# A change to a kernel

A Trainium2 kernel in raw Bass. Each change is traced through the code before it is run; then its result is given, and at the end why.

## The inputs

From the reference program:

~~~python
D_MODEL = 1024
BATCH = 1
SEQ = 512
DEPTH = 2
N_MIXERS = 2
N_LAYERS_A = (DEPTH + 1) // 2
N_LAYERS_B = DEPTH // 2
A_CHUNK = 128
A_D_FFN = 4 * D_MODEL
A_WIDTH = A_D_FFN // 2
A_GROUPS = 8
A_GROUP_DIM = A_WIDTH // A_GROUPS
B_HEAD_DIM = 64
B_HEADS = D_MODEL // (2 * B_HEAD_DIM)
B_V_DIM = 2 * B_HEAD_DIM
Q_BLOCK = 128
REL_BUCKETS = 32
REL_MAX_DISTANCE = 128
FFN_DIM = ((8 * D_MODEL // 3 + 127) // 128) * 128
CONV_WIDTH = 3
DEEPNORM_ALPHA = (2 * DEPTH) ** 0.25
DEEPNORM_BETA = (8 * DEPTH) ** -0.25
LN_EPS = 1e-5
kernel_name = "hybrid_gmlp_diffattn_convffn_deepnorm"
_drawn_inputs = setup_inputs
def setup_inputs(seed: int = 0) -> dict:
    key = jax.random.key(seed)
    ks = jax.random.split(key, 20)
    nrm = jax.random.normal
    f32 = jnp.float32
    x = nrm(ks[0], (BATCH, SEQ, D_MODEL), f32)
    positions = jnp.broadcast_to(jnp.arange(SEQ, dtype=jnp.int32)[None], (BATCH, SEQ))
    rel_bias_table = 0.5 * nrm(ks[1], (REL_BUCKETS, B_HEADS), f32)
    a_w_in = nrm(ks[2], (N_LAYERS_A, D_MODEL, A_D_FFN), f32) * D_MODEL ** -0.5
    a_norm_g = 1.0 + 0.02 * nrm(ks[3], (N_LAYERS_A, A_WIDTH), f32)
    a_norm_b = 0.02 * nrm(ks[4], (N_LAYERS_A, A_WIDTH), f32)
    a_w_s = nrm(ks[5], (N_LAYERS_A, A_GROUPS, A_CHUNK, A_CHUNK), f32) * A_CHUNK ** -0.5
    a_b_s = 1.0 + 0.1 * nrm(ks[6], (N_LAYERS_A, A_GROUPS, A_CHUNK), f32)
    a_w_out = nrm(ks[7], (N_LAYERS_A, A_WIDTH, D_MODEL), f32) * (A_WIDTH ** -0.5 * DEEPNORM_BETA)
    b_w_qkv = nrm(ks[8], (N_LAYERS_B, D_MODEL, 3 * D_MODEL), f32) * D_MODEL ** -0.5
    b_lambda = 0.1 * nrm(ks[9], (N_LAYERS_B, 4, B_HEAD_DIM), f32)
    b_subln_g = 1.0 + 0.02 * nrm(ks[10], (N_LAYERS_B, B_V_DIM), f32)
    b_w_out = nrm(ks[11], (N_LAYERS_B, B_HEADS * B_V_DIM, D_MODEL), f32) * (D_MODEL ** -0.5 * DEEPNORM_BETA)
    f_w_in = nrm(ks[12], (DEPTH, D_MODEL, 2 * FFN_DIM), f32) * D_MODEL ** -0.5
    f_conv_w = nrm(ks[13], (DEPTH, CONV_WIDTH, FFN_DIM), f32) * CONV_WIDTH ** -0.5
    f_conv_b = 0.02 * nrm(ks[14], (DEPTH, FFN_DIM), f32)
    f_w_down = nrm(ks[15], (DEPTH, FFN_DIM, D_MODEL), f32) * (FFN_DIM ** -0.5 * DEEPNORM_BETA)
    ln_g = 1.0 + 0.02 * nrm(ks[16], (DEPTH, 2, D_MODEL), f32)
    ln_b = 0.02 * nrm(ks[17], (DEPTH, 2, D_MODEL), f32)
    return {"x": x, "positions": positions, "rel_bias_table": rel_bias_table,
            "a_w_in": a_w_in, "a_norm_g": a_norm_g, "a_norm_b": a_norm_b,
            "a_w_s": a_w_s, "a_b_s": a_b_s, "a_w_out": a_w_out,
            "b_w_qkv": b_w_qkv, "b_lambda": b_lambda, "b_subln_g": b_subln_g,
            "b_w_out": b_w_out, "f_w_in": f_w_in, "f_conv_w": f_conv_w,
            "f_conv_b": f_conv_b, "f_w_down": f_w_down, "ln_g": ln_g, "ln_b": ln_b}
def setup_inputs(seed=0):
    import zlib
    import numpy as np
    out = dict(_drawn_inputs(seed))
    spreads = {}
    factors = {'a_norm_g': 32.455,
     'a_norm_b': 32.93,
     'b_lambda': 8.0,
     'b_subln_g': 22.298,
     'f_conv_b': 8.0,
     'a_b_s': 3.555}
    for name, (base, spread) in spreads.items():
        noise = np.random.default_rng([zlib.crc32(name.encode()), seed]).standard_normal(out[name].shape)
        drawn = base * np.exp(spread * noise) if base else spread * noise
        out[name] = __import__('jax').numpy.asarray(drawn.astype(out[name].dtype))
    for name, factor in factors.items():
        out[name] = (out[name] * factor).astype(out[name].dtype)
    return out
~~~

## The kernel

This version passes the check below. Parts that the changes do not touch are left out, as marked.

~~~python
import math
from contextlib import ExitStack
import concourse.bass as bass
from concourse import mybir
P = 128
NB = 512
UC = 2048
F32 = mybir.dt.float32
F32R = mybir.dt.float32r
I32 = mybir.dt.int32
ALU = mybir.AluOpType
ACT = mybir.ActivationFunctionType
AX = mybir.AxisListType
LN_EPS = 1e-5
FAR = 3.0e9
STARTS = [0, 1, 2, 3, 4, 5, 6, 7, 8, 12, 16, 23, 32, 46, 64, 91]
def bucket_bounds():
    half = len(STARTS)
    low, high = [0.0] * (2 * half), [0.0] * (2 * half)
    for b in range(half):
        last = STARTS[b + 1] - 1 if b + 1 < half else FAR
        low[b], high[b] = -float(last), -float(STARTS[b])
        low[half + b], high[half + b] = float(STARTS[b]), float(last)
    low[half] = high[half] = 0.5
    return list(zip(low, high))
def encoder_kernel(nc, x, positions, rel_bias_table, a_w_in, a_norm_g, a_norm_b, a_w_s, a_b_s,
                   a_w_out, b_w_qkv, b_lambda, b_subln_g, b_w_out, f_w_in, f_conv_w, f_conv_b,
                   f_w_down, ln_g, ln_b, bounds, out):
    S, D = x.shape[1], x.shape[2]
    TB = S // P
    KD = D // P
# ... lines 32 to 45 left out
    U_AU = U_AV + WIDTH * KD // UC
    U_AO = U_AU + WIDTH * KD // UC
    U_F = [U_AO + MA * D // UC, 0]
    U_D = [U_F[0] + 2 * FF * KD // UC, 0]
# ... lines 50 to 54 left out
    U_BO = U_V67 + 1
    U_F[1] = U_BO + D * KD // UC
    U_D[1] = U_F[1] + 2 * FF * KD // UC
    U_END = U_D[1] + FB * D // UC
    N_AV, N_AU = U_AU - U_AV, U_AO - U_AU
    frev = nc.dram_tensor("bias_by_distance", (H, SPAN), F32).ap()
    bias_dram = nc.dram_tensor("bias_by_query_key", (H, S, S), F32).ap()
    KB = 1024
    base = (nc.sbuf_base + 63) // 64 * 64
# ... lines 64 to 71 stand in the diff
    R_S = 96 * KB
    s_hi = at("s_hi", R_S, [P, 2, 2, S], F32R)
    s_lo = at("s_lo", R_S + 8 * KB, [P, 2, 2, S], F32R)
    ln_bc = at("ln_bc", 112 * KB, [P, 2, D])
    R_U = 120 * KB
    ws_raw = at("ws_raw", R_S, [P, GROUPS, P])
    conv_raw = at("conv_raw", R_S + 4 * KB, [NCP * FB, DEPTH, P])
    lam_bc = at("lam_bc", R_S + 5 * KB, [P, 4, HD])
    lam_pr = at("lam_pr", R_S + 6 * KB, [P, 2, HD])
# ... lines 81 to 106 left out
    qk_lo = at("qk_lo", R_S + 8 * KB, [P, 2, 2, S], F32R)
    x_hi = at("x_hi", R_U + 48 * KB, [P, UC], F32R)
    x_lo = at("x_lo", R_U + 56 * KB, [P, UC], F32R)
    y_hi = at("y_hi", R_U + 64 * KB, [P, UC], F32R)
    y_lo = at("y_lo", R_U + 72 * KB, [P, UC], F32R)
    sx_hi = at("sx_hi", R_U + 80 * KB, [P, 2, S], F32R)
    sx_lo = at("sx_lo", R_U + 44 * KB, [P, 2, S], F32R)
    w_sum = at("w_sum", 80 * KB, [P, 2, UC])
    more_hi = [at(f"more_hi{k}", R_U + (72 + 2 * k) * KB, [P, NB], F32R) for k in range(3)]
# ... lines 116 to 123 stand in the diff
    one_hot = at("one_hot", R_U + 64 * KB, [NBK, SPAN])
    one_hot_r = at("one_hot_r", R_U + 64 * KB, [NBK, SPAN], F32R)
    by_dist = at("by_dist", R_U + 68 * KB, [H, SPAN])
    g_acc = at("g_acc", R_U + 60 * KB, [P, H // 2, S])
    g_tab = at("g_tab", R_U + 72 * KB, [P, NBK, 2 + H])
    key_pos = at("key_pos", R_U + 76 * KB, [P, S], I32)
    not_row = at("not_row", R_U + 80 * KB, [1, S], I32)
    step_row = at("step_row", R_U + 82 * KB, [1, S], I32)
    g_reli = at("g_reli", R_U + 80 * KB, [P, S], I32)
# ... lines 133 to 175 left out
    with ExitStack() as ctx:
        bank = [ctx.enter_context(nc.psum_tensor(f"bank{b}", [P, NB], F32)) for b in range(8)]
        def sem(name):
            return ctx.enter_context(nc.semaphore(name))
        w_landed = [sem("w_landed0"), sem("w_landed1")]
        w_piece = [sem(f"w_piece{c}") for c in range(6)]
        piece_hi, piece_lo = sem("piece_hi"), sem("piece_lo")
        w_hi_done, w_lo_done, w_used = sem("w_hi_done"), sem("w_lo_done"), sem("w_used")
        s_hi_done, s_lo_done = sem("s_hi_done"), sem("s_lo_done")
        x_landed = [sem(f"x_landed{n}") for n in range(2 * TB)]
        acc_done, sums_done, stats_done, mean_done = sem("acc_done"), sem("sums_done"), sem("stats_done"), sem("mean_done")
        var_done, rstd_done, centred, rows_ready = sem("var_done"), sem("rstd_done"), sem("centred"), sem("rows_ready")
        turned, xt_hi_done, xt_lo_done = sem("turned"), sem("xt_hi_done"), sem("xt_lo_done")
        ln_landed, out_stored, tail_ready = sem("ln_landed"), sem("out_stored"), sem("tail_ready")
        setup_landed, pos_landed, norm_landed = sem("setup_landed"), sem("pos_landed"), sem("norm_landed")
        pool_init, ident_done, ones_made = sem("pool_init"), sem("ident_done"), sem("ones_made")
        set_pe, set_act, set_dve = sem("set_pe"), sem("set_act"), sem("set_dve")
        lam_step, dist_step, flag_done, tab_done = sem("lam_step"), sem("dist_step"), sem("flag_done"), sem("tab_done")
        v_mm, v_act, v_stats, v_mean, v_var, v_rstd = (sem("v_mm"), sem("v_act"), sem("v_stats"), sem("v_mean"),
                                                       sem("v_var"), sem("v_rstd"))
        v_scaled, v_gain, v_ready, vs_hi_done, vs_lo_done = (sem("v_scaled"), sem("v_gain"), sem("v_ready"),
                                                             sem("vs_hi_done"), sem("vs_lo_done"))
        y_half = sem("y_half")
        u_mm, mix_mm, u_act, y_biased, y_done = sem("u_mm"), sem("mix_mm"), sem("u_act"), sem("y_biased"), sem("y_done")
        gate_mm, up_mm, tap_mid, tap_left, tap_right, gelu_done, act_done = (
            sem("gate_mm"), sem("up_mm"), sem("tap_mid"), sem("tap_left"), sem("tap_right"), sem("gelu_done"),
            sem("act_done"))
        sum_done, cell_hi_done, cell_lo_done = sem("sum_done"), sem("cell_hi_done"), sem("cell_lo_done")
# ... lines 204 to 209 stand in the diff
        rs_done, c1_done, p0_done, mixp_done = sem("rs_done"), sem("c1_done"), sem("p0_done"), sem("mixp_done")
        at_mm, at_hi_done, at_lo_done = sem("at_mm"), sem("at_hi_done"), sem("at_lo_done")
        pv_mm, sq_hi_done, sq_lo_done, ms_mm, ln_done, rs_o_done, o_done = (
            sem("pv_mm"), sem("sq_hi_done"), sem("sq_lo_done"), sem("ms_mm"), sem("ln_done"), sem("rs_o_done"),
            sem("o_done"))
        by_dist_stored, bias_stored, general_stored = sem("by_dist_stored"), sem("bias_stored"), sem("general_stored")
        bias_landed = [sem(f"bias_landed{t}") for t in range(TB)]
        g_step, bias_made = sem("g_step"), sem("bias_made")
# ... lines 218 to 230 left out
        def hi_of(u):
# ... lines 232 to 234 left out
            if u + 1 in AFTER_OUT or u == U_QK0:
                return x_hi[:, :]
# ... lines 237 to 239 left out
        def lo_of(u):
# ... lines 241 to 243 left out
            if u + 1 in AFTER_OUT or u == U_QK0:
                return x_lo[:, :]
# ... lines 246 to 248 left out
        A11, A12, S1, S2, S4, S3, A22 = range(7)
        T1, T2, T3, T4 = range(4)
        M1, M2, M6, M7, M5, M3, M4 = range(7)
        PLAIN = 2
        NV = FB // 2 - PLAIN
        def cell_hi(par, m):
            return w_hi[:, par, NB * m:NB * m + NB] if m < 4 else more_hi[m - 4][:, :]
        def cell_lo(par, m):
            return w_lo[:, par, NB * m:NB * m + NB] if m < 4 else more_lo[m - 4][:, :]
        def cell_sum(par, m):
            return w_sum[:, par, NB * m:NB * m + NB] if m < 4 else more_sum[m - 4][:, :]
        def as_cell(ap):
            return ap.rearrange("p (k n) -> p k n", n=P)
        def raw_cell(par, b, a):
# ... lines 263 to 270 stand in the diff
        def count(l, per, v, n, i=None):
            return per * (NV * l + v) + n + (0 if i is None else i * per)
        def rows_of(u0, j):
            if u0 + j == U_BO + 3:
                return at_hi[:, 0:2, :], at_hi[:, 2:4, :]
            if u0 + j + 1 in AFTER_OUT:
                return sx_hi[:, :, :], sx_lo[:, :, :]
            return s_hi[:, j % 2, :, :], s_lo[:, j % 2, :, :]
        def row_count(e, t):
# ... lines 280 to 284 left out
        def mix_part(j, half):
            return bank[4 + 2 * j + half][:, :].rearrange("p (c n) -> p c n", c=2)
# ... lines 287 to 289 left out
        def _(sp):
            def load_unit(u, src, i=None, step=0, dst=None):
                if u >= 2:
                    sp.wait_ge(w_lo_done, u - 1 + (i * step if step else 0))
                to = w_raw[:, u % 2, :] if dst is None else dst
                sp.dma_start(to, src).then_inc(w_landed[u % 2], 16)
            def cols(w, c, n, k0=0, nk=KD):
# ... lines 297 to 317 left out
            def load_tokens_side(w, c0, u0, n, done=0):
                for g in range(done // 2, n // 2):
                    for j in range(2):
                        u = u0 + 2 * g + j
                        load_unit(u, cols(w, c0 + NB * g, NB, KD // 2 * j, KD // 2), dst=raw(u, NB))
# ... lines 323 to 351 left out
            def load_qk(h):
                u = qk_unit(h)
                sp.wait_ge(w_lo_done, u - 1)
                to = w_raw[:, u % 2, :].rearrange("p (k c n) -> p k c n", c=2, n=P)
                for c in range(2):
                    sp.dma_start(to[:, :, c, :], wq[:, :, c, h * P:h * P + P]).then_inc(w_landed[u % 2], 16)
# ... lines 358 to 391 left out
        def _(act_e):
            def weights(u, i=None, step=0, per=16):
# ... lines 394 to 399 left out
                elif u == U_QK0:
                    act_e.wait_ge(w_used, U_BV)
                elif u in AFTER_OUT or u - 1 in AFTER_OUT:
                    act_e.wait_ge(w_used, u - 3)
                elif u >= 2 and u + 1 not in AFTER_OUT and u + 2 not in AFTER_OUT:
                    act_e.wait_ge(w_used, u - 1 + more(step))
                act_e.copy(hi_of(u), w_raw[:, u % 2, :]).then_inc(w_hi_done, 1)
            def split_rows(e, t):
                act_e.wait_ge(turned, row_count(e, t))
                for h in range(2):
                    ins = act_e.copy(xt_hi[:, 4 * h:4 * h + 4, t * P:t * P + P],
# ... lines 411 to 415 left out
            def stationary(src, used, k, ready, count, i=None, step=0, to=None):
                more = (lambda m: i * m) if step else (lambda m: 0)
                act_e.wait_ge(ready, count)
                if used is not None:
                    act_e.wait_ge(w_used, used + more(step))
                act_e.copy(s_hi[:, k % 2, :, :] if to is None else to, src[:, bass.ds(i * (2 * step) + 2 * k, 2), :] if step else
                           src[:, 2 * k:2 * k + 2, :]).then_inc(s_hi_done, 1)
            def outward(src, u0, n, ready, count):
                def body(j, i=None, step=0):
                    weights(u0 + j + 1, i, step)
                    stationary(src, u0 + j, j + 1, ready, count, i, step)
# ... lines 427 to 434 left out
                stationary(src, None, n - 1, ready, count, to=rows_of(u0, n - 1)[0])
# ... lines 436 to 438 left out
            def piece(p):
                u, c, n = PIECES[p]
                act_e.wait_ge(w_piece[p], 16)
                ins = act_e.copy(w_hi[:, u, c * n:c * n + n], w_raw[:, u, c * n:c * n + n])
                ins.then_inc(w_hi_done if p in (3, 5) else piece_hi, 1)
            def x_half(t, h):
                act_e.wait_ge(turned, TB * h + t + 1)
                act_e.copy(xt_hi[:, 4 * h:4 * h + 4, t * P:t * P + P],
# ... lines 447 to 465 left out
            for h in range(2):
                ins = act_e.copy(wst[:, 4 * h:4 * h + 4, 0, :], bank[6 + h][:, :].rearrange("p (k n) -> p k n", n=P))
# ... lines 468 to 477 left out
            def v_split(m, i=None):
# ... lines 479 to 483 left out
                act_e.copy(gate_rows(m)[0].rearrange("p t n -> p (t n)"), src).then_inc(vs_hi_done, 1)
            def gate_unit(k, i=None, last=False):
# ... lines 486 to 489 left out
                if last:
# ... lines 491 to 501 left out
            gate_unit(N_AU - 1, last=True)
            outward(vy, U_AO, U_F[0] - U_AO, y_done, MA)
            def ffn(l):
# ... lines 505 to 507 left out
                def weights_at(u, i=None):
                    act_e.wait_ge(w_landed[u % 2], landed_count(u) + (0 if i is None else i * 16))
                    act_e.wait_ge(w_used, u - 1 + (0 if i is None else i * 2))
                    act_e.copy(w_hi[:, u % 2, :], w_raw[:, u % 2, :]).then_inc(w_hi_done, 1)
# ... lines 512 to 519 left out
                def group(g):
# ... lines 521 to 529 left out
                    if g:
                        combined((T3, T4))
# ... lines 532 to 534 left out
                    if g == 0:
                        combined((T1, T2))
                def combined(ks):
                    for k in ks:
                        act_e.wait_ge(comb_done, 4 * l + k + 1)
                        act_e.copy(comb_hi[k][:, :, :], comb[k][:, :, :]).then_inc(comb_hi_done, 1)
                def pair(v, i=None):
                    u = u0 + 2 * (PLAIN + v) + 1
                    par = u % 2
                    f = 2 * (PLAIN + v) + (0 if i is None else i * 2)
                    act_e.wait_ge(w_landed[par], landed_count(u) + (0 if i is None else i * 16))
                    act_e.wait_ge(w_used, u - 1 + (0 if i is None else i * 2))
                    for m, k in ((A11, 0), (A12, 1)):
                        act_e.copy(as_cell(cell_hi(par, m)), raw_cell(par, 0, k)).then_inc(cell_hi_done, 1)
                    for n, m in enumerate((S1, S2, S4, S3)):
                        act_e.wait_ge(sum_done, count(l, 4, v, n + 1, i))
                        act_e.copy(cell_hi(par, m), cell_sum(par, m)).then_inc(cell_hi_done, 1)
                    act_e.copy(as_cell(cell_hi(par, A22)), raw_cell(par, 1, 1)).then_inc(w_hi_done, 1)
# ... lines 553 to 559 stand in the diff
                    for j in range(2):
                        gelu(f + j, j)
                for g in range(PLAIN):
                    group(g)
                pair(0)
                with act_e.Fori(0, NV - 2) as i:
                    pair(1, i)
                pair(NV - 1)
                outward(act, U_D[l], (U_BV if l == 0 else U_END) - U_D[l], act_done, f0 + FB)
# ... lines 569 to 572 left out
            def values_hi(n):
                act_e.wait_ge(bv_mm, n + 1)
                if n < TB:
                    act_e.copy(val_hi[:, 0:H // 2, n, :],
                               bank[n][:, :].rearrange("p (k n) -> p k n", n=P)).then_inc(bv_hi_done, 1)
                else:
                    h, t = H // 2 + (n - TB) // 2 * 2, (n - TB) % 2 * 2
                    act_e.copy(val_hi[:, h:h + 2, t:t + 2, :].rearrange("p h t n -> p t h n"),
# ... lines 581 to 593 left out
            def probs_hi(h, k):
# ... lines 595 to 599 left out
                act_e.copy(at_hi[:, k, :], bank[5 + k % 2][:, :]).then_inc(at_hi_done, 1)
# ... lines 601 to 673 left out
            stationary(o_t, None, 3, o_done, H, to=rows_of(U_BO, 3)[0])
# ... lines 675 to 683 left out
        def _(dve):
# ... lines 685 to 689 left out
            def split_rows(e, t):
                dve.wait_ge(xt_hi_done, row_count(e, t))
                for h in range(2):
                    ins = dve.tensor_tensor(xt_lo[:, 4 * h:4 * h + 4, t * P:t * P + P],
                                            bank[2 * t + h][:, :].rearrange("p (k n) -> p k n", n=P),
                                            xt_hi[:, 4 * h:4 * h + 4, t * P:t * P + P], ALU.subtract)
                ins.then_inc(xt_lo_done, 1)
            def stationary(src, n, k, i=None, step=0, to=None):
                hi, lo = (s_hi[:, k % 2, :, :], s_lo[:, k % 2, :, :]) if to is None else to
                dyn = i * step if step else 0
                dve.wait_ge(s_hi_done, n + 1 + dyn)
                dve.tensor_tensor(lo, src[:, bass.ds(i * (2 * step) + 2 * k, 2), :] if step else
                                  src[:, 2 * k:2 * k + 2, :], hi, ALU.subtract).then_inc(s_lo_done, 1)
            def add_half(n, t, h):
                k = TB * n + t
                dve.wait_ge(acc_done, 2 * k + h + 1)
                half = x_tok[:, t, NB * h:NB * h + NB]
                dve.scalar_tensor_tensor(out=half, in0=half, scalar=ALPHA, in1=bank[2 * t + h][:, :],
                                         op0=ALU.mult, op1=ALU.add).then_inc(sums_done, 1)
# ... lines 709 to 711 left out
            def moments(n, t):
# ... lines 713 to 716 left out
                dve.tensor_scalar(r_ve[:, t:t + 1], r_mv[:, t, 1:2], LN_EPS, None, ALU.add).then_inc(var_done, 1)
# ... lines 718 to 729 left out
            def scale(n, t, cols=slice(0, D), nth=1):
# ... lines 731 to 733 left out
                return dve.scalar_tensor_tensor(out=x_tok[:, t, cols], in0=x_tok[:, t, cols], scalar=r_rs[:, t:t + 1],
                                                in1=ln_bc[:, 1, cols], op0=ALU.mult, op1=ALU.add)
# ... lines 736 to 759 left out
            def outward(src, u0, n, s0):
# ... lines 761 to 771 left out
                stationary(src, s0 + n - 1, n - 1, to=rows_of(u0, n - 1))
# ... lines 773 to 781 left out
            def x_half(t, h):
                dve.wait_ge(xt_hi_done, TB * h + t + 1)
                dve.tensor_tensor(xt_lo[:, 4 * h:4 * h + 4, t * P:t * P + P],
                                  bank[4 + t][:, :].rearrange("p (k n) -> p k n", n=P),
                                  xt_hi[:, 4 * h:4 * h + 4, t * P:t * P + P], ALU.subtract).then_inc(xt_lo_done, 1)
# ... lines 787 to 820 left out
            dve.tensor_tensor(step_row[:, 0:S - 1], key_pos[0:1, 1:S], not_row[:, 0:S - 1], ALU.add).then_inc(dist_step, 1)
# ... lines 822 to 825 left out
            dve.tensor_reduce(lam_s[:, :], lam_pr[:, :, :], AX.X, ALU.add).then_inc(lam_step, 1)
# ... lines 827 to 832 left out
            dve.tensor_scalar(neg_lam[:, :], lam_d[:, :], -LAMBDA_INIT, None, ALU.add).then_inc(lam_step, 1)
# ... lines 834 to 849 left out
            dve.tensor_scalar(v_ve[:, :], v_mv[:, :, 1], LN_EPS, None, ALU.add).then_inc(v_var, 1)
# ... lines 851 to 859 left out
            def v_block(m, i=None):
# ... lines 861 to 868 left out
                dve.tensor_tensor(v3, v3, row(1), ALU.add).then_inc(v_ready, 1)
            def v_lo(m, i=None):
# ... lines 871 to 873 left out
                hi, lo = gate_rows(m)
                dve.tensor_tensor(lo.rearrange("p t n -> p (t n)"), blk, hi.rearrange("p t n -> p (t n)"),
                                  ALU.subtract).then_inc(vs_lo_done, 1)
            def biased(k, i=None):
                dyn = 0 if i is None else i * 4
                for j in range(2):
# ... lines 880 to 884 left out
                    for half in range(2):
                        part = mix_part(j, half)
                        rows = ty[:, j, 2 * P * half:2 * P * half + 2 * P].rearrange("p (t n) -> p t n", n=P)
                        dve.tensor_tensor(rows, part[:, 0, :].rearrange("p (t n) -> p t n", n=P),
                                          b[:, 2 * half:2 * half + 2, :], ALU.add).then_inc(y_half, 1)
                    for half in range(2):
                        part = mix_part(j, half)
                        rows = ty[:, j, 2 * P * half:2 * P * half + 2 * P]
                        dve.wait_ge(y_half, 2 * m + 1 + half + dyn * 2)
                        ins = dve.tensor_tensor(rows, rows, part[:, 1, :], ALU.add)
# ... lines 895 to 934 left out
            def ffn(l):
                u0, f0 = U_F[l], FB * l
                def left(f, j):
                    dve.wait_ge(tap_mid, f0 + 1 + f)
                    dve.scalar_tensor_tensor(out=conv[:, j, 1:S], in0=bank[j][:, 0:S - 1],
                                             scalar=conv_p[:, l, bass.ds(f, 1)], in1=conv[:, j, 1:S],
                                             op0=ALU.mult, op1=ALU.add).then_inc(tap_left, 1)
                def right(f, j):
                    dve.wait_ge(tap_left, f0 + 1 + f)
                    dve.scalar_tensor_tensor(out=conv[:, j, 0:S - 1], in0=bank[j][:, 1:S],
                                             scalar=conv_p[:, l, bass.ds(f + 2 * FB, 1)],
                                             in1=conv[:, j, 0:S - 1], op0=ALU.mult, op1=ALU.add
# ... lines 947 to 950 left out
                def combine(k, hi, lo, n):
                    whole, part = comb[k][:, :, :], comb_part[k][:, :, :]
                    if k in (T1, T3):
                        step(dve.tensor_tensor(whole, x_cell(xt_hi, *hi), x_cell(xt_hi, *lo), ALU.subtract), n)
                        step(dve.tensor_tensor(part, x_cell(xt_lo, *hi), x_cell(xt_lo, *lo), ALU.subtract), n + 1)
                        dve.tensor_tensor(whole, whole, part, ALU.add).then_inc(comb_done, 1)
                    else:
                        step(dve.tensor_tensor(whole, x_cell(xt_hi, *hi), comb[lo][:, :, :], ALU.subtract), n)
                        dve.tensor_tensor(whole, whole, x_cell(xt_lo, *hi), ALU.add).then_inc(comb_done, 1)
                    dve.wait_ge(comb_done, 4 * l + k + 1)
                def group(g):
                    if g:
                        weights(u0 + 2 * g + 1)
                    if g == 1:
                        combine(T3, (1, 1), (0, 1), 4)
                        combine(T4, (1, 0), T2, 6)
# ... lines 967 to 971 left out
                    if g == 0:
                        dve.wait_ge(gate_mm, f0 + 1)
                        combine(T1, (0, 1), (0, 0), 1)
                        combine(T2, (1, 1), T1, 3)
                    else:
                        for k in (T1, T2, T3, T4):
                            dve.wait_ge(comb_hi_done, 4 * l + k + 1)
                            dve.tensor_tensor(comb_lo[k][:, :, :], comb[k][:, :, :], comb_hi[k][:, :, :], ALU.subtract
# ... lines 980 to 985 left out
                def sums(v, i=None):
# ... lines 987 to 989 left out
                    dve.wait_ge(w_used, u - 1 + (0 if i is None else i * 2))
                    to = {m: as_cell(cell_sum(par, m)) for m in (S1, S2, S3, S4)}
                    dve.tensor_tensor(to[S1], raw_cell(par, 1, 0), raw_cell(par, 1, 1), ALU.add).then_inc(sum_done, 1)
                    dve.wait_ge(sum_done, count(l, 4, v, 1, i))
                    dve.tensor_tensor(to[S2], to[S1], raw_cell(par, 0, 0), ALU.subtract).then_inc(sum_done, 1)
                    dve.wait_ge(sum_done, count(l, 4, v, 2, i))
                    dve.tensor_tensor(to[S4], raw_cell(par, 0, 1), to[S2], ALU.subtract).then_inc(sum_done, 1)
                    dve.tensor_tensor(to[S3], raw_cell(par, 0, 0), raw_cell(par, 1, 0), ALU.subtract).then_inc(sum_done, 1)
                    dve.wait_ge(sum_done, count(l, 4, v, 4, i))
                def lows(v, i=None):
                    u = u0 + 2 * (PLAIN + v) + 1
                    par = u % 2
                    for n, m in enumerate((A11, A12, S1, S2, S4, S3)):
                        dve.wait_ge(cell_hi_done, count(l, 6, v, n + 1, i))
                        hi, lo = cell_hi(par, m), cell_lo(par, m)
                        if m in (A11, A12):
                            ins = dve.tensor_tensor(as_cell(lo), raw_cell(par, 0, m - A11), as_cell(hi), ALU.subtract)
                        else:
                            ins = dve.tensor_tensor(lo, cell_sum(par, m), hi, ALU.subtract)
                        ins.then_inc(cell_lo_done, 1)
# ... lines 1010 to 1022 stand in the diff
                    for j in range(2):
                        dve.wait_ge(gelu_done, f0 + 1 + j + f)
                        block = act[:, bass.ds(f + j, 1), :].rearrange("p a n -> p (a n)")
                        dve.tensor_tensor(block, conv[:, j, :], block, ALU.mult).then_inc(act_done, 1)
                def pair(v, i=None):
                    u = u0 + 2 * (PLAIN + v) + 1
                    f = 2 * (PLAIN + v) + (0 if i is None else i * 2)
                    q11, q12, q21, q22 = (quarter(v, i, b, h) for b in range(2) for h in range(2))
                    if v:
                        last_add(v - 1, i)
                    sums(v, i)
                    if v:
                        gated(v - 1, i)
                    lows(v, i)
                    left(f, 0)
# ... lines 1038 to 1053 stand in the diff
                with dve.Fori(0, NV - 2) as i:
                    pair(1, i)
                pair(NV - 1)
                last_add(NV - 1)
                gated(NV - 1)
                outward(act, U_D[l], (U_BV if l == 0 else U_END) - U_D[l], S_D[l])
            enter(1, U_F[0])
            ffn(0)
            enter(2, U_BV)
# ... lines 1063 to 1074 left out
            def query_key(h, c):
                dve.wait_ge(qk_hi_done, 2 * h + c + 1)
                hi, lo = qk_hi[:, h % 2, c, :], qk_lo[:, h % 2, c, :]
                if c == 0:
                    ins = dve.scalar_tensor_tensor(out=lo, in0=query_key_bank(0)[:, :], scalar=HD ** -0.5, in1=hi,
                                                   op0=ALU.mult, op1=ALU.subtract)
                else:
                    ins = dve.tensor_tensor(lo, query_key_bank(1)[:, :], hi, ALU.subtract)
                ins.then_inc(qk_lo_done, 1)
            def scored(h, t):
# ... lines 1085 to 1087 left out
                for j in range(2):
                    dve.wait_ge(sc_mm, 2 * TB * h + 2 * t + j + 1)
                    dve.tensor_tensor_reduce(prob[:, t, j, :], score_bank(t, j)[:, :], bias_sb[:, t, :], -1.0, 3.0e38,
                                             ALU.add, ALU.min, nmax[:, t, j:j + 1]).then_inc(sc_done, 1)
# ... lines 1092 to 1098 left out
            def mixed(h, t):
# ... lines 1100 to 1102 left out
                dve.scalar_tensor_tensor(out=prob[:, t, 0, :], in0=prob[:, t, 1, :], scalar=c1[:, t:t + 1],
                                         in1=prob[:, t, 0, :], op0=ALU.mult, op1=ALU.add).then_inc(mixp_done, 1)
# ... lines 1105 to 1112 left out
            def square_lo(h):
                dve.wait_ge(sq_hi_done, h + 1)
                hi, lo = squares_of(h)
                dve.tensor_tensor(lo[:, :], o_sq[:, :], hi[:, :], ALU.subtract).then_inc(sq_lo_done, 1)
# ... lines 1117 to 1189 left out
            stationary(o_t, S_BO + 3, 3, to=rows_of(U_BO, 3))
# ... lines 1191 to 1208 left out
        def _(pe):
            def product(o, a_hi, a_lo, b_hi, b_lo, start, stop, frees=0):
                ins = pe.matmul(o, a_hi, b_hi, start=start, stop=False)
                if frees:
                    ins.then_inc(w_used, frees)
                pe.matmul(o, a_hi, b_lo, start=False, stop=False)
                return pe.matmul(o, a_lo, b_hi, start=False, stop=stop)
            def turn(e, t):
                pe.wait_ge(rows_ready, TB * (e - 1) + t + 1)
                for k in range(KD):
                    ins = pe.transpose(bank[2 * t + k // 4][:, k % 4 * P:k % 4 * P + P],
                                       x_tok[:, t, k * P:k * P + P], ident[:, :])
                    if k == 0 and t == 0:
                        ins.then_inc(w_used, 1)
# ... lines 1223 to 1225 left out
            def blocks(o, u, m, n, t0, tn, frees=0, rows=range(KD)):
                hi = hi_of(u).rearrange("p (k n) -> p k n", n=n)
                lo = lo_of(u).rearrange("p (k n) -> p k n", n=n)
                for k in rows:
                    ins = product(o[:, t0:t0 + tn], hi[:, k, m * P:m * P + P], lo[:, k, m * P:m * P + P],
                                  xt_hi[:, k, t0:t0 + tn], xt_lo[:, k, t0:t0 + tn], k == 0, k == KD - 1,
                                  frees if k == 0 else 0)
                return ins
            def half_rows(o, u, half, t, frees=0):
                hi = w_hi[:, u % 2, :].rearrange("p (k n) -> p k n", n=NB)
                lo = w_lo[:, u % 2, :].rearrange("p (k n) -> p k n", n=NB)
                for k in range(KD // 2):
                    kk = KD // 2 * half + k
                    ins = product(o[:, :], xt_hi[:, kk, t * P:t * P + P], xt_lo[:, kk, t * P:t * P + P],
                                  hi[:, k, :], lo[:, k, :], kk == 0, kk == KD - 1, frees if k == 0 else 0)
# ... lines 1241 to 1251 left out
            def tokens_group(g, u0, done, frees, between=None):
                for half in range(2):
                    if half and between:
                        between()
                    unit_ready(u0 + 2 * g + half)
                    for t in range(TB):
                        if half == 0 and g == 1 and t == 2:
                            pe.wait_ge(set_dve, 1)
                        if half == 0 and g >= 2:
                            pe.wait_ge(v_act, TB * (g - 2) + t + 1)
                        ins = half_rows(bank[4 * (g % 2) + t], u0 + 2 * g + half, half, t,
                                        (1 if half else frees) if t == 0 else 0)
                        if half == 1:
# ... lines 1265 to 1268 left out
            def out_unit(u0, j, ts, start=False, stop=False, frees=0, halves=(0, 1)):
                u = u0 + j
                hi = hi_of(u).rearrange("p (k n) -> p k n", n=D)
                lo = lo_of(u).rearrange("p (k n) -> p k n", n=D)
                rows_hi, rows_lo = rows_of(u0, j)
                for t in ts:
                    for h in halves:
                        for k in range(2):
                            c = slice(NB * h, NB * h + NB)
                            ins = product(bank[2 * t + h][:, :], rows_hi[:, k, t * P:t * P + P],
                                          rows_lo[:, k, t * P:t * P + P], hi[:, k, c], lo[:, k, c],
                                          start and k == 0, stop and k == 1, frees)
                            frees = 0
                        if stop:
                            ins.then_inc(acc_done, 1)
            def outward(u0, n, s0, e, first=1):
                held = 3 if e is None else 2
                loops = (n - 1 - held) // 2
                if loops > 1:
                    with pe.Fori(0, loops) as i:
                        for j in range(1, 3):
                            out_ready(u0, s0, j, i * 2)
                            out_unit(u0, j, range(TB), frees=1)
                for j in range(first + (2 * loops if loops > 1 else 0), n - held):
                    out_ready(u0, s0, j)
                    out_unit(u0, j, range(TB), frees=1)
                if e is None:
                    out_ready(u0, s0, n - 3)
                    out_unit(u0, n - 3, (0, 1), frees=1)
# ... lines 1298 to 1306 left out
                else:
                    out_ready(u0, s0, n - 2)
                    out_unit(u0, n - 2, (0,), frees=1)
# ... lines 1310 to 1333 left out
            def highs(n):
# ... lines 1335 to 1339 left out
                for t, k in cells(n):
                    cell(t, k, xt_hi, w_hi, k == 0)
            def lows(n):
# ... lines 1343 to 1346 left out
                for t, k in cells(n):
                    cell(t, k, xt_hi, w_lo)
                pe.wait_ge(xt_lo_done, n + 1)
                for t, k in cells(n):
                    cell(t, k, xt_lo, w_hi)
# ... lines 1352 to 1373 left out
            for g in range(GROUPS):
                ins = pe.transpose(bank[6 + g // 4][:, g % 4 * P:g % 4 * P + P], ws_raw[:, g, :], ident[:, :])
                if g == 0:
                    ins.then_inc(w_used, 1)
# ... lines 1378 to 1395 left out
            def gate(k, i=None, frees=0, js=range(2)):
                dyn = 0 if i is None else i * 4
                unit_ready(U_AU + k, 0 if i is None else i * 2)
                for j in js:
# ... lines 1400 to 1404 left out
                    blocks(bank[2 * (k % 2) + j], U_AU + k, j, 2 * P, 0, S, frees if j == 0 else 0).then_inc(u_mm, 1)
            def mix(k, i=None, frees=1):
                dyn = 0 if i is None else i * 4
                for j in range(2):
# ... lines 1409 to 1417 left out
                    for t in range(TB):
                        part = mix_part(j, t // 2)[:, :, t % 2 * P:t % 2 * P + P]
                        ins = pe.matmul(part, rows_hi[:, t, :], both, start=True, stop=False)
                        if frees and j == t == 0:
                            ins.then_inc(w_used, frees)
                        ins = pe.matmul(part[:, 0, :], rows_lo[:, t, :], both[:, 0, :], start=False, stop=True)
                    ins.then_inc(mix_mm, 1)
            gate(0, frees=1)
            gate(1, frees=1)
# ... lines 1427 to 1434 left out
            mix(N_AU - 2, frees=0)
# ... lines 1436 to 1439 left out
            S_BO = S_D[0] + U_BV - U_D[0]
            S_D[1] = S_BO + U_F[1] - U_BO
            out_ready(U_AO, S_AO, 0)
            pe.wait_ge(u_act, MA - 2)
            out_unit(U_AO, 0, (0,), start=True)
            pe.wait_ge(u_act, MA)
            out_unit(U_AO, 0, (1,), start=True)
            pe.wait_ge(y_done, MA)
            out_unit(U_AO, 0, (2, 3), start=True)
# ... lines 1449 to 1455 stand in the diff
                        unit_ready(u, 0 if i is None else i * 2)
                    else:
# ... lines 1458 to 1469 stand in the diff
                    for j in range(2):
                        pe.wait_ge(tap_right, f0 + 2 * g - 1 + j + dyn)
                        blocks(bank[j], u0 + 2 * g, j, 2 * P, 0, S, 1 if j == 0 else 0).then_inc(gate_mm, 1)
                def up_blocks(g):
                    unit_ready(u0 + 2 * g + 1)
                    for j in range(2):
                        pe.wait_ge(act_done, f0 + 2 * g - 1 + j)
                        blocks(bank[2 + j], u0 + 2 * g + 1, j, 2 * P, 0, S, 1 if j == 0 else 0).then_inc(up_mm, 1)
                def pair(v, i=None):
                    gate_blocks(PLAIN + v, i)
# ... lines 1480 to 1492 stand in the diff
                        ins.then_inc(gate_mm if c == 0 else up_mm, 1)
                unit_ready(u0)
                pe.wait_ge(xt_lo_done, row_count(e, 1))
                first_blocks(0, 0, 0, 1)
                first_blocks(0, 1, 0)
                unit_ready(u0 + 1)
                turn(e, 2)
                first_blocks(1, 0, 0)
# ... lines 1501 to 1514 left out
                pe.wait_ge(cells_read, count(l, 7, NV - 1, 6))
                out_ready(U_D[l], S_D[l], 0)
                out_unit(U_D[l], 0, (2, 3), start=True, frees=1)
# ... lines 1518 to 1526 left out
            def project(h, c, ks, frees=0):
# ... lines 1528 to 1539 left out
                ins = blocks(query_key_bank(c), u, c, 2 * P, 0, S, frees, ks)
                if ks[-1] == KD - 1:
                    ins.then_inc(q_mm if c == 0 else k_mm, 1)
            def value_pair(u, t, frees=0):
# ... lines 1544 to 1553 left out
                hi = w_hi[:, u % 2, :].rearrange("p (k n) -> p k n", n=2 * P)
                lo = w_lo[:, u % 2, :].rearrange("p (k n) -> p k n", n=2 * P)
                for k in range(KD):
                    ins = product(pair_bank(n)[:, t % 2 * 2 * P:t % 2 * 2 * P + 2 * P], xt_hi[:, k, t * P:t * P + P],
                                  xt_lo[:, k, t * P:t * P + P], hi[:, k, :], lo[:, k, :], k == 0, k == KD - 1,
                                  frees if k == 0 else 0)
                if t % 2:
                    ins.then_inc(bv_mm, 1)
            def scores(h, t):
# ... lines 1563 to 1566 left out
                for j in range(2):
# ... lines 1568 to 1572 left out
                    product(score_bank(t, j)[:, :], qk_hi[r, h % 2, 0, q], qk_lo[r, h % 2, 0, q],
                            qk_hi[r, h % 2, 1, :], qk_lo[r, h % 2, 1, :], True, True).then_inc(sc_mm, 1)
            def turn_probs(h, k, frees=0):
# ... lines 1576 to 1580 left out
                for t in range(TB):
# ... lines 1582 to 1585 left out
                    if k == t == 0 and frees:
                        ins.then_inc(w_used, frees)
                ins.then_inc(at_mm, 1)
            def values(h, k):
# ... lines 1590 to 1596 left out
                ins = product(bank[7][:, :], val_hi[:, h, k, :], val_lo[:, h, k, :], at_hi[:, k, :], at_lo[:, k, :],
# ... lines 1598 to 1600 left out
            def mean_square(h):
# ... lines 1602 to 1608 left out
                hi, lo = squares_of(h)
                pe.matmul(square_bank(h)[:, :], ones[:, :], hi[:, :], start=True, stop=False)
                pe.matmul(square_bank(h)[:, :], ones[:, :], lo[:, :], start=False, stop=True).then_inc(ms_mm, 1)
            project(0, 0, range(KD), 1)
            project(0, 1, range(KD))
# ... lines 1614 to 1618 left out
            project(1, 0, range(KD), 1)
            project(1, 1, range(KD))
            for h in range(H - 2):
# ... lines 1622 to 1635 left out
                project(h + 2, 0, range(6, KD))
                project(h + 2, 1, range(0, 4))
                mean_square(h)
                project(h + 2, 1, range(4, KD))
# ... lines 1640 to 1656 left out
            out_unit(U_BO, 0, (1,), start=True, frees=1)
# ... lines 1658 to 1683 left out
            out_unit(U_BO, 1, (2,), frees=1, halves=(0,))
# ... lines 1685 to 1688 left out
        def _(pool):
            def general_bias():
                per_bucket = 4 + 2 * (H // 2)
                per_block = 3 + NBK * per_bucket
                for half in range(2):
                    with pool.Fori(0, TB) as q:
                        at0 = q * per_block + half * TB * per_block
                        def step(ins, n):
                            ins.then_inc(g_step, 1)
                            count = pool.to_reg(at0 + n)
                            pool.wait_ge(pool_init, 3)
                            pool.wait_ge(g_step, count)
                        nq = not_q[:, bass.ds(q, 1)].broadcast_to([P, S])
                        step(pool.tensor_tensor(g_reli[:, :], key_pos[:, :], nq, ALU.add), 1)
                        step(pool.tensor_scalar(g_rel[:, :], g_reli[:, :], 1.0, None, ALU.add), 2)
                        step(pool.memset(g_acc[:, :, :], 0.0), 3)
                        with pool.Fori(0, NBK) as b:
                            at1 = b * per_bucket + 3
                            def part(ins, n):
                                ins.then_inc(g_step, 1)
                                count = pool.to_reg(at0 + at1 + n)
                                pool.wait_ge(pool_init, 3)
                                pool.wait_ge(g_step, count)
# ... lines 1712 to 1715 left out
                            for h in range(H // 2):
                                c = 2 + H // 2 * half + h
                                part(pool.tensor_scalar(g_term[:, :], g_hit[:, :], g_row[:, c:c + 1], None,
                                                        ALU.mult), 5 + 2 * h)
                                part(pool.tensor_tensor(g_acc[:, h, :], g_acc[:, h, :], g_term[:, :], ALU.add), 6 + 2 * h)
                        rows = bias_dram[H // 2 * half:H // 2 * half + H // 2, bass.ds(q * P, P), :]
                        pool.dma_start(rows.rearrange("h p k -> p h k"), g_acc[:, :, :]).then_inc(general_stored, 16)
                        count = pool.to_reg(q * 16 + (16 * TB * half + 16))
                        pool.wait_ge(pool_init, 3)
                        pool.wait_ge(general_stored, count)
# ... lines 1726 to 1856 left out
~~~

## The check

Each version is built for the chip and then run in the instruction-level simulator with its race detector on. The run must end, and the outputs must be finite and agree with the reference within bounds. A version can fail by a data race, a semaphore race, a deadlock, NaN or inf, wrong values, a read of memory that it has not written, or a refusal by the build. The simulator fills memory that was never written with NaN and refuses most reads of bytes that still belong to an earlier tile. The race detector takes semaphore waits and drains, with what follows from them, as order. Queue order serves between TensorE's matmuls and transposes, except in the row-tile case below; on another engine it does not order a compute instruction's write after an earlier compute instruction's read, whatever the distance. It also counts as data races, when nothing orders them, two engines on one PSUM bank and 32-partition quadrant, reads included; two matmuls from different row tiles of one tiling mode into one bank and quadrant; and two Pool instructions in which different Q7 cores both read or both write the same 16 partitions, the cores being counted from each operand's start partition. A wait on an engine's compute instruction covers its earlier compute instructions. Most reads of SBUF or PSUM bytes last written under another tensor's name are refused, padding included.

## Change 1, to the kernel above

~~~diff
--- before.py
+++ after.py
@@ -64,8 +64,8 @@
     def at(name, off, shape, dt=F32):
         return nc.alloc_sbuf_tensor_at(name, shape, dt, offset=base + off)
     x_tok = at("x_tok", 0, [P, TB, D])
-    xt_hi = at("xt_hi", 16 * KB, [P, KD, S], F32R)
-    xt_lo = at("xt_lo", 32 * KB, [P, KD, S], F32R)
+    xt_both = at("xt_both", 16 * KB, [P, 2, KD, S], F32R)
+    xt_hi, xt_lo = xt_both[:, 0, :, :], xt_both[:, 1, :, :]
     w_raw = at("w_raw", 48 * KB, [P, 2, UC])
     w_hi = at("w_hi", 64 * KB, [P, 2, UC], F32R)
     w_lo = at("w_lo", 80 * KB, [P, 2, UC], F32R)
@@ -116,8 +116,8 @@
     more_lo = [at(f"more_lo{k}", R_U + (78 + 2 * k) * KB, [P, NB], F32R) for k in range(3)]
     more_sum = [at(f"more_sum{k}", R_U + (78 + 2 * k) * KB, [P, NB]) for k in range(3)]
     COMB = [R_U + 48 * KB, R_U + 56 * KB, 112 * KB, R_U + 64 * KB]
-    comb_hi = [at(f"comb_hi{k}", COMB[k], [P, KD // 2, 2 * P], F32R) for k in range(4)]
-    comb_lo = [at(f"comb_lo{k}", COMB[k] + 4 * KB, [P, KD // 2, 2 * P], F32R) for k in range(4)]
+    comb_both = [at(f"comb_both{k}", COMB[k], [P, 2, KD // 2, 2 * P], F32R) for k in range(4)]
+    comb_hi, comb_lo = [c[:, 0, :, :] for c in comb_both], [c[:, 1, :, :] for c in comb_both]
     comb_part = [at(f"comb_part{k}", COMB[k], [P, KD // 2, 2 * P]) for k in range(4)]
     comb = [at(f"comb{k}", COMB[k] + 4 * KB, [P, KD // 2, 2 * P]) for k in range(4)]
     dist_row = at("dist_row", R_U + 60 * KB, [NBK, SPAN])
@@ -204,6 +204,7 @@
         comb_step, comb_done, comb_hi_done, comb_lo_done = (sem("comb_step"), sem("comb_done"), sem("comb_hi_done"),
                                                             sem("comb_lo_done"))
         cells_mm, m1_copied, cells_read = sem("cells_mm"), sem("m1_copied"), sem("cells_read")
+        half_read = sem("half_read")
         bv_mm, bv_hi_done, bv_lo_done = sem("bv_mm"), sem("bv_hi_done"), sem("bv_lo_done")
         q_mm, k_mm, qk_hi_done, qk_lo_done = sem("q_mm"), sem("k_mm"), sem("qk_hi_done"), sem("qk_lo_done")
         sc_mm, sc_done, exp_done = sem("sc_mm"), sem("sc_done"), sem("exp_done")
@@ -263,8 +264,12 @@
             return w_raw[:, par, :].rearrange("p (k n) -> p k n", n=2 * P)[:, 4 * a:4 * a + 4, P * b:P * b + P]
         def x_cell(xt, a, s):
             return xt[:, 4 * a:4 * a + 4, 2 * P * s:2 * P * s + 2 * P]
-        def cell_bank(m):
-            return bank[(2, 3, 4, 5, 6, 7, 2)[m]][:, 0:2 * P]
+        def x_both(a, s):
+            return xt_both[:, :, 4 * a:4 * a + 4, 2 * P * s:2 * P * s + 2 * P]
+        def cell_bank(m, half):
+            return bank[(2, 3, 4, 5, 6, 7, 2)[m]][:, 2 * P * half:2 * P * half + 2 * P]
+        def cell_banks(m):
+            return bank[(2, 3, 4, 5, 6, 7, 2)[m]][:, :].rearrange("p (h n) -> p h n", h=2)
         def quarter(v, i, b, s):
             f = 2 * PLAIN + 2 * v + (0 if i is None else i * 2)
             return act[:, bass.ds(f + b, 1), 2 * P * s:2 * P * s + 2 * P].rearrange("p a n -> p (a n)")
@@ -553,7 +558,7 @@
                     for j in range(2):
                         middle(f + j, j)
                     act_e.wait_ge(cells_mm, count(l, 7, v, 1, i))
-                    act_e.copy(quarter(v, i, 1, 1), cell_bank(M1)).then_inc(m1_copied, 1)
+                    act_e.copy(quarter(v, i, 1, 1), cell_bank(M1, 0)).then_inc(m1_copied, 1)
                     weights_at(u + 1, i)
                     if v == NV - 1:
                         stationary(act, None, 0, act_done, f0 + 2)
@@ -1010,13 +1015,15 @@
                     dve.wait_ge(w_hi_done, u + 1 + (0 if i is None else i * 2))
                     dve.tensor_tensor(as_cell(cell_lo(par, A22)), raw_cell(par, 1, 1), as_cell(cell_hi(par, A22)),
                                       ALU.subtract).then_inc(w_lo_done, 1)
-                def add(v, i, to, have, m, after=0):
+                def add(v, i, to, have, m, n, after=0):
                     if after:
                         dve.wait_ge(cells_read, count(l, 7, v, after, i))
                     dve.wait_ge(cells_mm, count(l, 7, v, m + 1, i))
-                    dve.tensor_tensor(to, have, cell_bank(m), ALU.add).then_inc(cells_read, 1)
+                    dve.tensor_tensor(to, have, cell_bank(m, 0), ALU.add).then_inc(half_read, 1)
+                    dve.wait_ge(half_read, count(l, 8, v, n, i))
+                    dve.tensor_tensor(to, to, cell_bank(m, 1), ALU.add).then_inc(cells_read, 1)
                 def last_add(v, i=None):
-                    add(v, i, quarter(v, i, 1, 0), quarter(v, i, 1, 0), M4)
+                    add(v, i, quarter(v, i, 1, 0), quarter(v, i, 1, 0), M4, 8)
                 def gated(v, i=None):
                     f = 2 * (PLAIN + v) + (0 if i is None else i * 2)
                     dve.wait_ge(cells_read, count(l, 7, v, 7, i))
@@ -1038,16 +1045,18 @@
                     left(f + 1, 1)
                     right(f, 0)
                     dve.wait_ge(m1_copied, count(l, 1, v, 1, i))
-                    add(v, i, q11, q22, M2)
+                    dve.tensor_tensor(q22, q22, cell_bank(M1, 1), ALU.add).then_inc(half_read, 1)
+                    dve.wait_ge(half_read, count(l, 8, v, 1, i))
+                    add(v, i, q11, q22, M2, 2)
                     right(f + 1, 1)
-                    add(v, i, q12, q22, M6)
+                    add(v, i, q12, q22, M6, 3)
                     weights(u + 1, 0 if i is None else i * 2)
-                    add(v, i, q21, q12, M7, 2)
-                    add(v, i, q12, q12, M5)
-                    add(v, i, q22, q21, M5, 3)
+                    add(v, i, q21, q12, M7, 4, 2)
+                    add(v, i, q12, q12, M5, 5)
+                    add(v, i, q22, q21, M5, 6, 3)
                     if v == NV - 1:
                         stationary(act, S_D[l], 0)
-                    add(v, i, q12, q12, M3, 4)
+                    add(v, i, q12, q12, M3, 7, 4)
                 for g in range(PLAIN):
                     group(g)
                 pair(0)
@@ -1449,7 +1458,7 @@
             outward(U_AO, U_F[0] - U_AO, S_AO, 1)
             def ffn(l, e):
                 u0, f0 = U_F[l], FB * l
-                def multiply(v, i, m, w, x_hi, x_lo, frees=0):
+                def multiply(v, i, m, w, x, frees=0):
                     u = u0 + 2 * (PLAIN + v) + 1
                     hi, lo = as_cell(cell_hi(u % 2, w)), as_cell(cell_lo(u % 2, w))
                     if w == A22:
@@ -1458,12 +1467,18 @@
                         pe.wait_ge(cell_lo_done, count(l, 6, v, w + 1, i))
                     if m == M4:
                         pe.wait_ge(m1_copied, count(l, 1, v, 1, i))
+                        pe.wait_ge(half_read, count(l, 8, v, 1, i))
                     elif v:
                         pe.wait_ge(cells_read, count(l, 7, v, {M1: 7, M2: 1, M6: 2, M7: 3, M5: 5, M3: 6}[m] - 7, i))
-                    for k in range(KD // 2):
-                        ins = product(cell_bank(m), hi[:, k, :], lo[:, k, :], x_hi[:, k, :], x_lo[:, k, :],
-                                      k == 0, k == KD // 2 - 1, frees if k == 0 else 0)
-                    ins.then_inc(cells_mm, 1)
+                    last = KD // 2 - 1
+                    for k in range(last):
+                        ins = pe.matmul(cell_banks(m), hi[:, k, :], x[:, :, k, :], start=k == 0, stop=False)
+                        if frees and k == 0:
+                            ins.then_inc(w_used, frees)
+                        pe.matmul(cell_bank(m, 0), lo[:, k, :], x[:, 0, k, :], start=False, stop=False)
+                    pe.matmul(cell_bank(m, 0), lo[:, last, :], x[:, 0, last, :], start=False, stop=False)
+                    pe.matmul(cell_banks(m), hi[:, last, :], x[:, :, last, :], start=False, stop=True
+                              ).then_inc(cells_mm, 1)
                 def gate_blocks(g, i=None):
                     dyn = 0 if i is None else i * 2
                     unit_ready(u0 + 2 * g, dyn)
@@ -1480,13 +1495,13 @@
                     if v == 0:
                         pe.wait_ge(act_done, f0 + 2 * PLAIN)
                         pe.wait_ge(comb_lo_done, 4 * l + 4)
-                    multiply(v, i, M1, A11, x_cell(xt_hi, 0, 0), x_cell(xt_lo, 0, 0), 1)
-                    multiply(v, i, M2, A12, x_cell(xt_hi, 1, 0), x_cell(xt_lo, 1, 0))
-                    multiply(v, i, M6, S2, comb_hi[T2], comb_lo[T2])
-                    multiply(v, i, M7, S3, comb_hi[T3], comb_lo[T3])
-                    multiply(v, i, M5, S1, comb_hi[T1], comb_lo[T1])
-                    multiply(v, i, M3, S4, x_cell(xt_hi, 1, 1), x_cell(xt_lo, 1, 1))
-                    multiply(v, i, M4, A22, comb_hi[T4], comb_lo[T4])
+                    multiply(v, i, M1, A11, x_both(0, 0), 1)
+                    multiply(v, i, M2, A12, x_both(1, 0))
+                    multiply(v, i, M6, S2, comb_both[T2])
+                    multiply(v, i, M7, S3, comb_both[T3])
+                    multiply(v, i, M5, S1, comb_both[T1])
+                    multiply(v, i, M3, S4, x_both(1, 1))
+                    multiply(v, i, M4, A22, comb_both[T4])
                 def first_blocks(c, j, t0, frees=0):
                     ins = blocks(bank[2 * c + j], u0 + c, j, 2 * P, t0, 2 * P, frees)
                     if t0:
~~~

### Trace

1. The diff in order.
- `xt_both` [P,2,KD,S] replaces `xt_hi` and `xt_lo`, which become views of it.
- `comb_both` does the same for `comb_hi` and `comb_lo`, four times.
- The semaphore `half_read` is added.
- `x_both`, `cell_bank(m, half)` and `cell_banks(m)` are added, on banks 2 to 7.
- ScalarE's M1 copy reads half 0 only.
- `add` becomes two VectorE adds and takes a count `n`. `last_add` uses 8.
- `pair` on VectorE gains an add of M1's half 1 into q22, and counts 1 to 7.
- `multiply` takes one x with both parts and issues 8 matmuls instead of 12. M4 gains a `half_read` wait.
- The seven calls pass `x_both` or `comb_both`.

2. Bytes. `xt_both` takes 2·8·512·4 = 32 KiB from 16 KiB, so it ends at 48 KiB, where `w_raw` begins. Its second half starts at 32 KiB, exactly the old `xt_lo`. Each `comb_both` takes 2·4·256·4 = 8 KiB, and its second half is at `COMB[k] + 4 * KB`, the old `comb_lo`. No address moves.

3. Are the new names written before they are read? `split_rows` and `x_half` write `xt_hi` and `xt_lo`, which now carry the name `xt_both` on both engines. `act_e.copy(comb_hi[k]...)` and the VectorE subtract into `comb_lo[k]` write both halves of `comb_both`. The aliases `comb` and `comb_part` still take their float32 values earlier. `combine(T4, (1, 0), T2, 6)` reads `comb[T2]` before the group 1 loop writes `comb_lo[T2]` over it, an order that is unchanged. Pair 0 waits for `comb_lo_done` 4l+4 before any multiply, so all four are complete.

4. Is the wide matmul legal? The moving operand `x[:, :, k, :]` is [128, 2, 256], 512 columns, with dim 0 giving the partitions. Its outer step is KD·S = 4096 elements for `xt_both` and 1024 for `comb_both`, within the 16-bit field. `cell_banks(m)` is [128, 2, 256] over 512 fp32, exactly one 2 KiB bank. The Trainium skill's PSUM page gives 512 fp32 as the limit for one output, so it fits. Indexing a view again is something `raw_cell` already does.

5. Accumulation, M1 by hand:
- k=0: hi·[x_hi | x_lo] with start writes both halves, then lo·x_hi adds to half 0.
- k=1 and k=2 repeat this without start.
- k=3: lo·x_hi adds to half 0, then hi·[x_hi | x_lo] adds to both with stop.

Could start clear the wrong bits? The PSUM page says that it clears the whole bank over the written quadrants, and that same matmul rewrites every column. Nothing else in the bank has to survive. The sum of the halves is hi·x_hi + lo·x_hi + hi·x_lo, the old three products. `cells_mm` sits on the last matmul, and matmuls complete in program order, so both halves are covered.

6. Counts. FFN_DIM is 2816, so FB = 22 and NV = 22/2 − 2 = 9. On VectorE, pair 0 increments `half_read` for M1, M2, M6, M7, M5, M5, M3: values 1 to 7. Pair 1 with i=0 begins with `last_add(0, 0)`, which increments to 8 and waits for count(0,8,0,8,0) = 8. Its M1 add then reaches 9, and count(0,8,1,1,0) = 9. In a middle trip, i=3, `last_add` waits for 8+24 = 32, the end of pair 3, and M1 waits for 8+1+24 = 33. The last loop trip is i=6, pair 7. Pair 8 waits for 64 in `last_add(7)`, then 65, and the final `last_add(8)` waits for 72. Layer 1 starts from 8·9 = 72 and waits for 73. All agree.

7. `cells_read` still gets seven increments per pair, on each second add. Every first add is followed by its own `half_read` wait, so all increments of the new semaphore come from one engine, one by one. Could another increment satisfy a wait meant for one of them? No other engine increments it.

8. VectorE hazards in one pair. ScalarE writes q22 from half 0, and `dve.wait_ge(m1_copied, ...)` precedes the q22 add. The wait for `half_read` 1 precedes q11 = q22 + M2. Each `to` is reread only after its `half_read` wait. q21 reads q12 after `cells_read` 2, the completed M6 pair of adds. The M5 add then overwrites q12, whose read was the instruction at `half_read` 4, already waited for. q22 = q21 + M5 has `after` 3, so q21 is complete; the old q22's last reader was at `half_read` 3, also waited for. M3 has `after` 4, so q12 holds both M5 halves. `last_add` rewrites q21, whose reader was at `half_read` 6, waited for, and its value was covered by `cells_read` 3. `gated` waits for 7, which covers the fourth quarter's second add.

9. Banks. Bank 2 carries M1 and M4. ScalarE reads half 0 and VectorE half 1 of that bank: could they meet? VectorE waits for `m1_copied` first. M4's start then needs `m1_copied` and `half_read` 1, so both readers are finished. The next M1 waits for `cells_read` at count(l,7,v,0), the prior M4's second add. For M2, M6, M7, M5 and M3 the numbers 1, 2, 3, 5, 6 name the last second add on each bank; M5's 5 covers its double use. After the last pair, `out_unit` with t 2 and 3 writes banks 4 to 7 behind `cells_read` 6, past M3. The waits for banks 2 and 3 there are left out and not changed.

10. Entry to pair 0. Bank 2 was read in full width for group 1; `act_done` f0+4 closes that, whichever columns M1 writes. Banks 4 to 7 were used whole as banks by the old code too, and their earlier readers are ordered through `comb_lo_done`, a later VectorE instruction.

11. Deadlock. M4 on TensorE waits for VectorE's M1 half add. That add needs `lows`, both `left` calls, `right(f, 0)` and `m1_copied`. These need the gate products, ScalarE's `middle`, and `cells_mm` of M1, all issued before M4. ScalarE copies M1 before it waits for anything that needs M4. VectorE's adds up to M3 need only products issued earlier than M4. No cycle forms.

12. Weight release. `frees` remains on M1's first matmul, following all earlier TensorE work. The reordered k=3 products read the same `hi`, `lo` and x slices after the same waits. A22's wait on `w_lo_done` is kept.

13. Weighing. No fault was found. The riskiest new access is VectorE's read of `cell_bank(M1, 1)` against M4's start on bank 2, closed by `pe.wait_ge(half_read, count(l, 8, v, 1, i))`. The remaining doubt lies in left-out lines that might use `xt_hi` as a tensor rather than a view, and in the builder's treatment of it. The forecast is a pass.

Verdict before the run: it passes the check (chance of passing: 88 in 100).

### Result

The version passed the check.

## Why change 1 passed

A near version read memory that it had not written, or went out of bounds:

~~~text
RuntimeError: Attempt to read data for sbuf tensor xt_both_52 (id: 9) accessed memory that's potentially conflicting with
  - xt_hi_50 (line 65, 
~~~

From that version to this one:

~~~diff
--- before.py
+++ after.py
@@ -65,7 +65,6 @@
         return nc.alloc_sbuf_tensor_at(name, shape, dt, offset=base + off)
     x_tok = at("x_tok", 0, [P, TB, D])
-    xt_hi = at("xt_hi", 16 * KB, [P, KD, S], F32R)
-    xt_lo = at("xt_lo", 32 * KB, [P, KD, S], F32R)
     xt_both = at("xt_both", 16 * KB, [P, 2, KD, S], F32R)
+    xt_hi, xt_lo = xt_both[:, 0, :, :], xt_both[:, 1, :, :]
     w_raw = at("w_raw", 48 * KB, [P, 2, UC])
     w_hi = at("w_hi", 64 * KB, [P, 2, UC], F32R)
@@ -118,7 +117,6 @@
     more_sum = [at(f"more_sum{k}", R_U + (78 + 2 * k) * KB, [P, NB]) for k in range(3)]
     COMB = [R_U + 48 * KB, R_U + 56 * KB, 112 * KB, R_U + 64 * KB]
-    comb_hi = [at(f"comb_hi{k}", COMB[k], [P, KD // 2, 2 * P], F32R) for k in range(4)]
-    comb_lo = [at(f"comb_lo{k}", COMB[k] + 4 * KB, [P, KD // 2, 2 * P], F32R) for k in range(4)]
     comb_both = [at(f"comb_both{k}", COMB[k], [P, 2, KD // 2, 2 * P], F32R) for k in range(4)]
+    comb_hi, comb_lo = [c[:, 0, :, :] for c in comb_both], [c[:, 1, :, :] for c in comb_both]
     comb_part = [at(f"comb_part{k}", COMB[k], [P, KD // 2, 2 * P]) for k in range(4)]
     comb = [at(f"comb{k}", COMB[k] + 4 * KB, [P, KD // 2, 2 * P]) for k in range(4)]
~~~

The easiest place to break was the name under which the wide moving operand is read. `x_both(a, s)` reads `xt_both`, while `split_rows` and `x_half` write through `xt_hi` and `xt_lo`. `xt_hi, xt_lo = xt_both[:, 0, :, :], xt_both[:, 1, :, :]` makes those writes writes to `xt_both`. The line `comb_hi, comb_lo = [c[:, 0, :, :] for c in comb_both], ...` does the same for the combined cells.

The near version allocated `xt_hi` and `xt_lo` separately at 16 KB and 32 KB, the same bytes as `xt_both`. Its message names a read of `xt_both_52` that conflicts with `xt_hi_50`. The rule comes from the check: most reads of bytes last written under another tensor's name are refused. Its `comb_hi`/`comb_lo` tensors had the same fault, likely the next refusal (not run).

The arithmetic holds too. Each wide product fills 2 × 256 = 512 fp32 columns, one bank by the PSUM page. `start` on k=0 covers both halves, and VectorE adds the halves. M4's restart of bank 2 waits for `m1_copied` and for `half_read` at `count(l, 8, v, 1, i)`, so both readers of M1 have finished. Whether a chip gives the right result is not run.

The trace in hindsight. The forecast was right. Step 3 decided it: the views put every write of the split rows and combined cells under the names that `multiply` reads. Steps 5, 6, 8 and 9 close the accumulation, the counts and the bank reuse. Recounted: FB = 22, NV = 9, eight `half_read` increments per pair, waits 32 and 33 at i=3, 64, 65 and 72 at the end, then 73 in layer 1. Steps 9 and 10 lean partly on left-out lines, for banks 2 and 3 after the last pair and for earlier readers of banks 4 to 7; the result settles these for the simulator. It also settles step 13's doubt whether left-out lines and the builder accept `xt_hi` as a view.

To carry over. When one operand is widened to span two buffers that were separate tensors, check that the last writer of those bytes before the new read reaches them through the same allocation as that read, since most reads of bytes last written under another name are refused by this check. Then check that each half of the doubled output is read before its bank is started again.
